# A change to a kernel

A Trainium2 kernel in raw Bass. Each change is traced through the code before it is run; then its result is given, and at the end why.

## The inputs

From the reference program:

~~~python
D_MODEL = 2048
BATCH = 1
SEQ = 256
DEPTH = 1
GRID_W = 64
CTX_LEN = 256
EPS = 1e-6
A_WIDTH = D_MODEL // 2
A_HEAD = 64
A_HEADS = A_WIDTH // A_HEAD
A_DECAY_RANK = 64
A_ICLR_RANK = 64
A_LN_EPS = 64e-5
B_WIDTH = D_MODEL // 2
B_HEADS = 4
B_KEY = B_WIDTH // 2
B_DK = B_KEY // B_HEADS
B_DV = B_WIDTH // B_HEADS
B_GATE_RANK = 16
B_GATE_NORM = 16.0
B_CHUNK = 64
IN_SIZES = (3 * A_WIDTH, A_WIDTH, 2 * A_DECAY_RANK, 2 * A_ICLR_RANK,
            B_KEY, B_KEY, B_WIDTH, B_WIDTH, 2 * B_GATE_RANK, D_MODEL, D_MODEL)
P_IN = 3 * A_WIDTH + A_WIDTH + 2 * A_DECAY_RANK + 2 * A_ICLR_RANK + 2 * B_KEY + 2 * B_WIDTH + 2 * B_GATE_RANK + 2 * D_MODEL
_first_inputs = first_inputs
_narrow_inputs = first_inputs
DEPTH_2 = 2
HEAD_DIM = 128
ROPE_THETA = 10000.0
NORM_EPS = 1e-6
A_HEADS_2 = 8
A_WIDTH_2 = A_HEADS_2 * HEAD_DIM
DIL_CONFIGS = ((128, 1), (512, 4), (2048, 16))
B_VDIM = 2 * HEAD_DIM
B_WIDTH_2 = B_HEADS * B_VDIM
Q_BLOCK = 128
C_HEADS = D_MODEL // HEAD_DIM
def setup_inputs(seed=0):
    out = dict(first_inputs(seed))
    for name, value in second_inputs(seed + 1).items():
        if name != "x":
            out[name + "_2"] = value
    return out
def setup_inputs(seed=0):
    import zlib
    import numpy as np
    out = dict(_drawn_inputs(seed))
    spreads = {}
    factors = {'norm_ab_2': 4.393, 'subln_ab_2': 8.0, 'norm_c_2': 8.0, 'final_norm_2': 2.84}
    for name, (base, spread) in spreads.items():
        noise = np.random.default_rng([zlib.crc32(name.encode()), seed]).standard_normal(out[name].shape)
        drawn = base * np.exp(spread * noise) if base else spread * noise
        out[name] = __import__('jax').numpy.asarray(drawn.astype(out[name].dtype))
    for name, factor in factors.items():
        out[name] = (out[name] * factor).astype(out[name].dtype)
    return out
~~~

## The kernel

This version passes the check below. Parts that the changes do not touch are left out, as marked.

~~~python
import itertools
import math
from contextlib import ExitStack
import concourse.bass as bass
from concourse import mybir
F32 = mybir.dt.float32
F32R = mybir.dt.float32r
ALU = mybir.AluOpType
ACT = mybir.ActivationFunctionType
AX = mybir.AxisListType
P = 128
T = 256
# ... lines 13 to 17 left out
C = 64
# ... lines 19 to 38 left out
NARROW = 32
# ... lines 40 to 61 left out
def build(nc, stream, narrow, xT, par, pair_par, gk_w, consts, consts2, outT):
    ctx = ExitStack()
    with ctx:
        def sb(name, cols, dt=F32, parts=P):
            return ctx.enter_context(nc.sbuf_tensor(name, [parts, cols], dt))
# ... lines 67 to 81 left out
        ps = ctx.enter_context(nc.psum_tensor("ps", [P, 8, 512], F32))
# ... lines 83 to 86 left out
            def wait(self, eng, value):
                eng.wait_ge(self.sem, value + self.base)
# ... lines 89 to 125 left out
        def split_hi(act, slot, s):
# ... lines 127 to 135 left out
            nc.scalar.activation(high, raw[slot], ACT.Copy).then_inc(hi_done, 1)
# ... lines 137 to 155 left out
        def parts_copy(act, held, bank):
            return nc.scalar.activation(held, ps[:, bank, T:], ACT.Copy)
        def parts_sum(dve, held, bank):
            return nc.vector.tensor_tensor(ps[:, bank, 0:T], ps[:, bank, 0:T], held, ALU.add)
        def mm_wide(pe, slot, s, bank, hl, k0, first, last, tile_ready=None):
# ... lines 161 to 173 left out
        both = slice(0, 2)
# ... lines 175 to 334 left out
        def act_row(act, q):
# ... lines 336 to 338 left out
            nc.scalar.activation(row[:, q % 2, :], ps[:, 1 - q % 2, 0:P], ACT.Copy).then_inc(s_row, 1)
# ... lines 340 to 367 left out
        def act_narrow(act, n):
            act.wait_ge(nraw_in[n], 16)
            nc.scalar.activation(nhi[:, n, 0:NW], nraw[n], ACT.Copy).then_inc(nhi_done, 1)
        def act_mod(act):
# ... lines 372 to 378 left out
            nc.scalar.activation(part, ps[:, 7, :], ACT.Copy).then_inc(s_part, 1)
# ... lines 380 to 423 left out
        def pe_lora(pe, kt):
# ... lines 425 to 430 left out
            cols = slice(NARROW * k, NARROW * k + P)
            nc.tensor.matmul(ps[:, 4, :], nhi[:, half, cols], ahi[:, :, kt, :], **ends[0])
            nc.tensor.matmul(ps[:, 4, :], nhi[:, half, cols], alo[:, :, kt, :], start=False, stop=False)
            ins = nc.tensor.matmul(ps[:, 4, :], nlo[:, half, cols], ahi[:, :, kt, :], **ends[1])
# ... lines 435 to 444 left out
        def act_lora(act):
# ... lines 446 to 452 left out
            nc.scalar.activation(LWA[:, 1, :], ps[:, 3, :], ACT.Copy).then_inc(s_lcp, 1)
# ... lines 454 to 458 left out
            for n in range(2):
                split_lo(pool, 2 * n, 2 * n)
                split_lo(pool, 2 * n + 1, 2 * n + 1)
                pool_narrow(pool, n)
        place = [0]
        def area(cols):
            a = place[0]
            place[0] += cols
            assert place[0] <= WORK, place[0]
            return W[:, a:a + cols]
        YA = area(KT // 2 * T).rearrange("p (k t) -> p k t", t=T)
        dd = "p (d t) -> p d t"
        turns = [area(1024).rearrange(dd, d=2) for _ in range(2)]
        halves = [area(512) for _ in range(2)]
        KA = area(1024).rearrange(dd, d=2)
        assert place[0] == KEYS_AT
        BE = area(1024).rearrange(dd, d=2)
        MB = area(1024).rearrange(dd, d=2)
        YY = area(1024).rearrange(dd, d=2)
        XT = area(1024).rearrange(dd, d=2)
        TA, CW = MB, YY
        YY5 = YY[:, 0, 0:T].rearrange("p (b t) -> p b t", b=2)
        MK = area(1024).rearrange(dd, d=2)
        BKR = area(1024)
        BKR5 = BKR.rearrange("p (h d b c t) -> p h b d c t", h=2, b=2, d=2, c=2)
        tok1 = area(1024)
        tok2 = area(1024)
        BT = tok1.rearrange("p (d c f) -> p d c f", d=2, c=4)
        KTK = tok2.rearrange("p (d c f) -> p d c f", d=2, c=4)
        VT = area(512).rearrange("p (c f) -> p c f", c=4)
        assert place[0] == SUMS_AT
        RR, UU = area(P), area(P)
        SD = area(P).rearrange(dd, d=2)
        ST = area(256).rearrange("p (b d v) -> p b d v", b=2, d=2)
        decays = [area(16).rearrange("p (q d) -> p q d", d=2) for _ in range(2)]
        kck = area(1024)
        kc, kkn = kck[:, 0:512], kck[:, 512:]
        rc, vc = area(256), area(512)
        zt, zs, bon, bonp = area(256), area(256), area(256), area(256)
        pad0 = area(396)
        padk = pad0.rearrange("p (y x) -> p y x", y=6)
        padr = area(396).rearrange("p (y x) -> p y x", y=6)
        padc = area(258)
        params = [area(NPP) for _ in range(2)]
        hpar = area(8)
        ysum, ydev, ytmp, yrs = (tok2[:, T * n:T * n + T] for n in range(4))
        kst_ = small[:, 64:68]
        one = cns[:, CN["one"]].rearrange("p (d t) -> p d t", d=2)
        merge = cns[:, CN["merge"]].rearrange("p (l d t) -> p l d t", l=4, d=2)
        last = cns[:, CN["last"]].rearrange("p (d t) -> p d t", d=2)
        strict = cns[:, CN["strict"]].rearrange("p (d t) -> p d t", d=2)
        incl = cns[:, CN["incl"]].rearrange("p (d t) -> p d t", d=2)
        eye = cns[:, CN["eye"]]
        keep = cns[:, CN["keep"]]
        ORDER = ((4, 5, 6, 7, 0, 1, 2, 3), (7, 6, 5, 4, 3, 2, 1, 0))
        LEVELS = 5
        names = ("pst_in:16 hp:3 pad_k:2 pad_v:2 pad_r:1 conv_k:12 conv_v:12 conv_r:9 kk:1 kksq:1 "
                 "nrm_mm:1 lnn:1 rsn:1 kkn_ok:1 lora_mm:4 tw_ok:2 ta_ok:2 logw:1 cw:2 exps:2 ar_ok:4 dec_ok:3 "
# ... lines 517 to 523 stand in the diff
        def pair_unit(j, n):
            return S_PAIR + j * U_PAIR + n
        def sp_pairs(sp):
            for i in range(PAIRS):
                if i < 2:
                    sp.dma_start(params[i], pair_par[i]).then_inc(R["pst_in"].sem, 16)
                for n in range(0 if i else 5, U_PAIR):
                    s = pair_unit(i, n)
                    sp.wait_ge(lo_done, s - RING + 1)
                    load_unit(sp, s % RING, U_BASE + s)
        def side(n):
            return slice(C * n, C * n + C)
        def quarter(n, d):
            return slice(C * n + H * d, C * n + H * d + H)
        def cell(h, a, b=0):
            o = (h * 4 + a * 2 + b) * C
            return slice(o, o + C)
        def chunk(c):
            return slice(C * c, C * c + C)
        H = C // 2
        def cell_x(d, h, a, e):
            o = (((h * 2 + a) * 2 + d) * 2 + e) * C
            return slice(o, o + C)
        def spaced(x, n):
            return x.rearrange("p (q g m) -> p q g m", g=16, m=1 << n)
        def halved(x, n, d):
            return x.rearrange("p (q two m) -> p q two m", two=2, m=1 << n)[:, :, d, :]
        def pieces(pe, s, out, sel, k0, per):
            high, low = parts_of(s)
            pe.wait_ge(lo_done, s + 1)
            for k in range(UK):
                mh, ml = ahi[:, sel, k0 + k, :], alo[:, sel, k0 + k, :]
                nc.tensor.matmul(out, high[:, k, :], mh, start=k0 + k == 0, stop=False)
                nc.tensor.matmul(out, high[:, k, :], ml, start=False, stop=False)
                ins = nc.tensor.matmul(out, low[:, k, :], mh, start=False, stop=k0 + k == KT - 1)
                if k == UK - 1:
                    ins.then_inc(unit_used, 1)
                if (k + 1) % per == 0:
                    yield
        def key_bank(j):
            return 1 if j else 5
        def proj(pe, j):
            def tile(n, out, sel, per):
                for u in range(2):
                    yield from pieces(pe, pair_unit(j, n + u), out, sel, UK * u, per)
            if j:
                R["pad_v"].wait(pe, 2 * j)
            else:
                pe.wait_ge(s_root, 1)
            yield from tile(0, ps[:, key_bank(j), :], both, 1)
            if j:
                R["bonp_ok"].wait(pe, j)
            yield from tile(2, ps[:, 0, 0:T], 0, 2)
            if j:
                R["pad_k"].wait(pe, 2 * j + 2)
            yield from tile(4, ps[:, 1, :], both, 1)
            R["lnn"].wait(pe, j + 1)
            yield from tile(6, ps[:, 0, 0:T], 0, 2)
        def gla_first(pe):
            R["pad_v"].wait(pe, 2 * PAIRS)
            for u in range(2):
                yield from pieces(pe, S_GLA + u, ps[:, 1, :], both, UK * u, 1)
            R["bonp_ok"].wait(pe, PAIRS)
            for n in range(2):
                for u in range(2):
                    yield from pieces(pe, S_GLA + 2 + 2 * n + u, ps[:, 0, T * n:T * n + T], 0, UK * u, 2)
            for u in range(2):
                yield from pieces(pe, S_GLA + 6 + u, ps[:, 2, :], both, UK * u, 1)
        def pe_lora_out(pe, j, a):
            for d in range(2):
                nc.tensor.matmul(ps[:, 6 + d, :], params[j % 2][side(d), PP_W2 + P * a:PP_W2 + P * a + P],
                                 LWA[side(d), a, :], start=True, stop=True).then_inc(R["lora_mm"].sem, 1)
        def head_sum(out, high, low):
            nc.tensor.matmul(out, headr, high, start=True, stop=False)
            return nc.tensor.matmul(out, headr, low, start=False, stop=True)
        def pe_knorm(pe, j):
            if not j:
                R["headr"].wait(pe, 1)
            R["ksl"].wait(pe, j + 1)
            R["pad_r"].wait(pe, j + 1)
            head_sum(ps[:, 0, :], key_hi, key_lo).then_inc(R["nrm_mm"].sem, 1)
        def both_ways(q):
            for d in range(2):
                c = ORDER[d][q]
                for h in range(2):
# ... lines 609 to 616 stand in the diff
            def fill(n):
                for _ in range(n):
                    next(feed, None)
            def square(left, right, bank):
                for d in range(2):
                    for c in range(8):
                        for h in range(2):
                            ins = nc.tensor.matmul(ps[side(c % 2), bank + h, cell(d, c // 4, c // 2 % 2)],
                                                   left[side(h), d, chunk(c)], right[side(h), d, chunk(c)],
                                                   start=True, stop=True)
                return ins
            def keys(h):
                for d in range(2):
                    for c in range(8):
                        ins = nc.tensor.matmul(ps[side(c % 2), 7, cell(d, c // 4, c // 2 % 2)],
                                               KA[side(h), d, chunk(c)], AL[side(h), d, chunk(c)], start=True, stop=True)
                ins.then_inc(R["prod_k"].sem, 1)
            def queries(h):
                for kind, vec in enumerate((BE, KA)):
                    for d in range(2):
                        for c in range(4):
                            o = ((d * 2 + kind) * 2 + c // 2) * C
                            ins = nc.tensor.matmul(ps[side(c % 2), 7, o:o + C], vec[side(h), d, chunk(c)],
                                                   RHO[side(h), d, chunk(c)], start=True, stop=True)
                ins.then_inc(R["prod_q"].sem, 1)
            def merged(lv, d):
                for h, a, e, b in cells():
                    o = (h * 2 + a) * H
                    ins = nc.tensor.matmul(ps[side(e), 2 + 2 * d + b, o:o + H], MB[side(b), d, cell(h, a, e)],
                                           halved(X[side(b), cell_x(d, h, a, e)], lv, d), start=True, stop=True)
                ins.then_inc(R["y_mm"].sem, 1)
            def merged_last():
                for h, a, e, b, d in itertools.product(range(2), repeat=5):
                    o, m, x = (h * 2 + a) * H, cell(h, a, e).start + H * (1 - d), cell_x(d, h, a, e).start + H * d
                    p = quarter(b, d)
                    ins = nc.tensor.matmul(ps[quarter(e, 1 - d), 2 + b, o:o + H], MB[p, d, m:m + H], X[p, x:x + H],
                                           start=True, stop=True)
                ins.then_inc(R["y_mm"].sem, 1)
            def grown(lv, d):
                for h, a, b, e in cells():
                    y = ((b * 2 + h) * 2 + a) * H
                    ins = nc.tensor.matmul(spaced(ps[side(b), 2 + 2 * d + e, :], lv)[:, :, h * 2 + a, :],
                                           XT[side(e), d, cell(h, a, b)],
                                           YY[side(e), d, y:y + H].rearrange("p (q m) -> p q m", m=1 << lv),
                                           start=True, stop=True)
                ins.then_inc(R["x_mm"].sem, 1)
            def grown_last():
                for h, a, b, e, d in itertools.product(range(2), repeat=5):
                    o, y = ((h * 2 + a) * 2 + b) * H, (h * 2 + a) * H
                    x = cell(h, a, b).start + H * (1 - d)
                    p = quarter(e, 1 - d)
                    ins = nc.tensor.matmul(ps[quarter(e, d), 4, o:o + H], YY5[p, b, y:y + H], XT[p, d, x:x + H],
                                           start=True, stop=True)
                ins.then_inc(R["xtf_mm"].sem, 1)
            def turn_tiles(lv):
                R["xt_ev"].wait(pe, i * 10 + 2 * lv - 2)
                if lv == 2 and i:
                    R["lnv"].wait(pe, i)
                for d, t, b in itertools.product(range(2), range(4), range(2)):
                    o, x = C * (4 * d + t), P * (t * 2 + d)
                    ins = nc.tensor.transpose(ps[:, (6, 0)[b], o:o + C], X[side(b), x:x + P], ident[side(b), side(b)])
# ... lines 678 to 690 left out
            def to_tokens(lv):
                if lv == 1:
                    turned(BE[:, 0, :]).then_inc(R["bt_mm"].sem, 1)
                elif lv == 2:
                    R["ev_mk"].wait(pe, i * 2 + 1)
                    turned(BE[:, 1, :]).then_inc(R["bt_mm"].sem, 1)
                elif lv == 3:
                    R["ev_mk"].wait(pe, i * 2 + 2)
                    turned(KA[:, 0, :]).then_inc(R["kt_mm"].sem, 1)
                elif lv == 4:
                    R["ev_q"].wait(pe, i * 2 + 1)
                    turned(KA[:, 1, :]).then_inc(R["kt_mm"].sem, 1)
                else:
                    R["ev_q"].wait(pe, i * 2 + 2)
                    R["conv_v"].wait(pe, i * 12 + 12)
                    turned(vc).then_inc(R["vt_mm"].sem, 1)
            def products(lv):
                if lv == 1:
                    R["bt_ok"].wait(pe, i * 2 + 1)
                    keys(0)
                elif lv == 2:
                    R["bt_ok"].wait(pe, i * 2 + 2)
                    keys(1)
                elif lv == 3:
                    R["kt_ok"].wait(pe, i * 2 + 1)
                    R["rho_ok"].wait(pe, i + 1)
                    queries(0)
                elif lv == 4:
                    R["kt_ok"].wait(pe, i * 2 + 2)
                    queries(1)
            R["be_ok"].wait(pe, i + 1)
            R["ar_ok"].wait(pe, i * 4 + 4)
            square(BE, AL, 2).then_inc(R["prod_b"].sem, 1)
            fill(1)
            square(AL, BE, 4).then_inc(R["prod_a"].sem, 1)
            fill(2)
            pe.addr_align(256, offset=100, max_nops=0)
            R["ka_ok"].wait(pe, i + 1)
            R["zc"].wait(pe, i + 1)
            if i:
                R["ml"].wait(pe, i)
                head_sum(ps[:, 0, 0:T], sum_hi, sum_lo).then_inc(R["mean_mm"].sem, 1)
            fill(2)
            R["ev_mb"].wait(pe, i * 2 + 2)
            for lv in range(1, LEVELS):
                for d in range(2):
                    if lv == 1:
                        R["ev_x"].wait(pe, i * 2 + d + 1)
                    else:
                        R["x_up"].wait(pe, i * 8 + (lv - 2) * 2 + d + 1)
                    merged(lv, d)
                if lv == 1:
                    turn(lv, 0)
                else:
                    turn_tiles(lv)
                fill(1)
                to_tokens(lv)
                if lv == 1:
                    turn(lv, 1)
                    if i:
                        R["dsq"].wait(pe, i)
                        head_sum(ps[:, 0, T:], sum_hi, sum_lo).then_inc(R["var_mm"].sem, 1)
                fill(1)
                R["xt_ev"].wait(pe, i * 10 + lv * 2)
                for d in range(2):
                    R["y_ev"].wait(pe, i * 9 + (lv - 1) * 2 + d + 1)
                    grown(lv, d)
                products(lv)
            fill(1)
            R["x_up"].wait(pe, i * 8 + 8)
            merged_last()
            turn_tiles(LEVELS)
            to_tokens(LEVELS)
            fill(2)
            R["xt_ev"].wait(pe, i * 10 + 10)
            R["bl"].wait(pe, i + 1)
            head_sum(ps[:, 0, 0:T], sum_hi, sum_lo).then_inc(R["bonus_mm"].sem, 1)
            R["y_ev"].wait(pe, i * 9 + 9)
            grown_last()
        def pe_scan(pe, i, feed):
            j = i + 1
            AL, RHO = turns[i % 2], halves[i % 2].rearrange(dd, d=2)
            def fill(n):
                for _ in range(n):
                    next(feed, None)
# ... lines 776 to 783 stand in the diff
            if j < PAIRS:
                R["hp"].wait(pe, j * 3 + 3)
                pe_lora_out(pe, j, 0)
            for q in range(8):
                old = ST[:, q % 2]
                if q:
                    R["taken"].wait(pe, i * 7 + q)
                    R["st_ok"].wait(pe, i * 13 + 2 * q - 1)
                    for d, h, tile, b, a, e, cols in both_ways(q):
# ... lines 793 to 807 stand in the diff
                        ins = nc.tensor.matmul(ps[side(h), 6 + d, cols], old[side(h), d], RHO[side(h), d, cols],
# ... lines 809 to 817 stand in the diff
                    pe_lora_out(pe, j, 1)
                R["u_ev"].wait(pe, i * 8 + q + 1)
                if q < 7:
                    for d, h, tile, b, a, e, cols in both_ways(q):
# ... lines 822 to 833 stand in the diff
                        ins.then_inc(R["out_mm"].sem, 1)
                if q == 2 and j < PAIRS:
                    pe_knorm(pe, j)
                fill(fills[q][2])
        def pe_pairs(pe, first):
            for _ in range(2):
                next(first)
            R["hp"].wait(pe, 3)
            pe.wait_ge(s_lcp, 1)
            pe_lora_out(pe, 0, 0)
            for _ in range(4):
                next(first)
            pe.wait_ge(s_lcp, 2)
            R["tw_ok"].wait(pe, 2)
            pe_lora_out(pe, 0, 1)
            for _ in range(14):
                next(first)
            pe_knorm(pe, 0)
            for _ in first:
                pass
            for i in range(PAIRS):
                feed = proj(pe, i + 1) if i + 1 < PAIRS else gla_first(pe)
                pe_inverse(pe, i, feed)
                pe_scan(pe, i, feed)
            return feed
        def image(bank):
            return ps[:, bank, 0:T].rearrange("p (y x) -> p y x", y=4)
        def act_hi(act, j, n):
            s = pair_unit(j, n)
            split_hi(act, s % RING, s)
        def act_tanh_w(act, j):
            if j:
                R["xtf"].wait(act, j * 2)
            for d in range(2):
                R["lora_mm"].wait(act, j * 4 + d + 1)
                nc.scalar.activation(turns[j % 2][:, d, :], ps[:, 6 + d, :], ACT.Tanh, bias=hpar[:, d:d + 1],
                                     scale=0.5).then_inc(R["tw_ok"].sem, 1)
        def act_tanh_a(act, j):
            for d in range(2):
                R["lora_mm"].wait(act, j * 4 + 2 + d + 1)
                nc.scalar.activation(TA[:, d, :], ps[:, 6 + d, :], ACT.Tanh, bias=hpar[:, 2 + d:3 + d],
                                     scale=0.5).then_inc(R["ta_ok"].sem, 1)
        def act_pad_k(act, j):
            act.wait_ge(unit_used, pair_unit(j, 2))
            if j:
                R["conv_v"].wait(act, j * 12)
            nc.scalar.activation(padk[:, 1:5, 1:65], image(key_bank(j)), ACT.Copy).then_inc(R["pad_k"].sem, 1)
            nc.scalar.activation(padc[:, 1:257], ps[:, key_bank(j), T:], ACT.Copy).then_inc(R["pad_k"].sem, 1)
        def act_pad_r(act, j):
            act.wait_ge(unit_used, pair_unit(j, 4))
            if j:
                R["conv_r"].wait(act, j * 9)
            nc.scalar.activation(padr[:, 1:5, 1:65], image(0), ACT.Copy).then_inc(R["pad_r"].sem, 1)
        def act_pad_v(act, j):
            act.wait_ge(unit_used, pair_unit(j, 6))
            R["conv_k"].wait(act, j * 12 + 12)
            nc.scalar.activation(padk[:, 1:5, 1:65], image(1), ACT.Copy).then_inc(R["pad_v"].sem, 1)
            nc.scalar.activation(padc[:, 1:257], ps[:, 1, T:], ACT.Copy).then_inc(R["pad_v"].sem, 1)
        def act_exp_neg(act, j):
            R["cw"].wait(act, j * 2 + 2)
            if j:
                R["kt_mm"].wait(act, 2 * j)
# ... lines 896 to 899 left out
        def act_ksq(act, j):
# ... lines 901 to 905 left out
            nc.scalar.activation(key_hi, halves[j % 2], ACT.Copy).then_inc(R["ksh"].sem, 1)
        def act_ysum(act, i):
            R["out_mm"].wait(act, i + 1)
            nc.scalar.activation(ysum, ps[:, 6, 0:T], ACT.Copy).then_inc(R["ys1"].sem, 1)
# ... lines 910 to 918 left out
        def act_var_ln(act, i, bank=0):
# ... lines 920 to 924 left out
        def act_inverse(act, i):
            def turned(lv, n):
                R["t_mm"].wait(act, i * 10 + (lv - 1) * 2 + n + 1)
                if lv == 1:
                    nc.scalar.activation(XT[:, n, :], ps[:, 6, :], ACT.Copy).then_inc(R["xt_ev"].sem, 1)
                else:
                    out = XT.rearrange("p d (c b t) -> p (d c) b t", b=2, t=C)[:, :, n, :]
                    nc.scalar.activation(out, ps[:, (6, 0)[n], :].rearrange("p (c t) -> p c t", t=C), ACT.Copy)\
                        .then_inc(R["xt_ev"].sem, 1)
            def token_beta(d):
                R["bt_mm"].wait(act, i * 2 + d + 1)
                nc.scalar.activation(tok1[:, 512 * d:512 * d + 512], ps[:, 7, :], ACT.Copy).then_inc(R["bt_ok"].sem, 1)
            def token_key(d):
                R["kt_mm"].wait(act, i * 2 + d + 1)
                nc.scalar.activation(tok2[:, 512 * d:512 * d + 512], ps[:, 7, :], ACT.Copy).then_inc(R["kt_ok"].sem, 1)
# ... lines 940 to 942 left out
            R["z_ok"].wait(act, i)
            nc.scalar.activation(zt, ps[:, 0, 0:T], ACT.Copy).then_inc(R["zc"].sem, 1)
            if i:
                R["ys_ok"].wait(act, i)
                nc.scalar.activation(sum_hi, ysum, ACT.Copy).then_inc(R["mh"].sem, 1)
                act_hi(act, i + 1, 3)
                R["dev_ok"].wait(act, i)
                nc.scalar.activation(sum_hi, ydev, ACT.Square, scale=0.125).then_inc(R["vh"].sem, 1)
            else:
                R["ev_x"].wait(act, 2)
                act_hi(act, 1, 1)
                act_hi(act, 1, 2)
            turned(1, 0)
            turned(1, 1)
            token_beta(0)
            if i:
                act_var_ln(act, i - 1)
                act_var_exp(act, i - 1)
            else:
                act_hi(act, 1, 3)
            turned(2, 0)
            turned(2, 1)
            R["bon_ok"].wait(act, i + 1)
            nc.scalar.activation(sum_hi, bon, ACT.Copy).then_inc(R["bh"].sem, 1)
            token_beta(1)
            turned(3, 0)
            turned(3, 1)
            R["pair_done"].wait(act, i)
            if 1 <= i < PAIRS - 1:
                act.dma_start(params[(i + 1) % 2], pair_par[i + 1]).then_inc(R["pst_in"].sem, 16)
            if i == PAIRS - 1:
                R["ar_ok"].wait(act, 4 * PAIRS)
                R["kd2"].wait(act, PAIRS)
                act.dma_start(gkw_all[0:32, :], gk_w.rearrange("r d n -> r (d n)")).then_inc(G["gw_in"].sem, 16)
            token_key(0)
            act_hi(act, i + 1, 4)
            turned(4, 0)
            turned(4, 1)
            token_key(1)
            R["zc"].wait(act, i + 1)
            nc.scalar.activation(zs, zt, ACT.Tanh, scale=0.5).then_inc(R["tz"].sem, 1)
            turned(5, 0)
            R["vt_mm"].wait(act, i + 1)
            nc.scalar.activation(VT, ps[:, 7, :].rearrange("p (c f) -> p c f", c=4), ACT.Copy).then_inc(R["vt_ok"].sem, 1)
            turned(5, 1)
        def act_scan(act, i):
            j = i + 1
            def rhs(q):
                R["rhs_mm"].wait(act, i * 8 + q + 1)
                nc.scalar.activation(RR.rearrange("p (h v) -> p h v", h=2), ps[:, 2:4, 0:C], ACT.Copy)\
                    .then_inc(R["rhs_ev"].sem, 1)
                if 0 < q < 7:
                    kept(q)
            def kept(q):
                R["st_ok"].wait(act, i * 13 + 2 * q - 1)
                for d in range(2):
                    nc.scalar.activation(SD[:, d, :], ST[:, q % 2, d, :], ACT.Copy, scale=decays[i % 2][:, q, d:d + 1])\
# ... lines 1000 to 1006 stand in the diff
                    rhs(q)
                    solved(q)
                    if q % 2 == 0:
                        act_hi(act, j, 5 + q // 2)
                return
            rhs(0)
            act_pad_k(act, j)
            solved(0)
            act_tanh_w(act, j)
            rhs(1)
            act_hi(act, j, 5)
            solved(1)
            act_tanh_a(act, j)
            rhs(2)
            act_ksq(act, j)
            solved(2)
            act_pad_r(act, j)
            act_hi(act, j, 6)
            rhs(3)
            act_norm_ln(act, j)
            solved(3)
            act_norm_exp(act, j)
            act_exp_neg(act, j)
            rhs(4)
            act_exp(act, j)
            solved(4)
            act_hi(act, j, 7)
            rhs(5)
            act_hi(act, j + 1, 0)
            solved(5)
            rhs(6)
            act_pad_v(act, j)
            solved(6)
            act_hi(act, j + 1, 1)
            rhs(7)
            act_hi(act, j + 1, 2)
            solved(7)
        def act_pairs(act):
            R["pad_zero"].wait(act, 3)
            act_pad_k(act, 0)
            act_tanh_w(act, 0)
            act_hi(act, 0, 5)
            nc.scalar.activation(LG[:, :], ps[0:32, 4, :], ACT.Copy).then_inc(s_lcp, 1)
            act_exp_neg(act, 0)
            act_tanh_a(act, 0)
            act_exp(act, 0)
            act_hi(act, 0, 6)
            act_pad_r(act, 0)
            act_hi(act, 0, 7)
            act.wait_ge(s_masks, 16)
            nc.scalar.activation(headr, headw, ACT.Copy).then_inc(R["headr"].sem, 1)
            act_ksq(act, 0)
            R["kconst"].wait(act, 3)
            act_norm_ln(act, 0)
            act_norm_exp(act, 0)
            act_hi(act, 1, 0)
            act_pad_v(act, 0)
# ... lines 1064 to 1132 left out
        def dve_conv_v(dve, j):
            if j:
                R["vt_mm"].wait(dve, j)
# ... lines 1136 to 1147 left out
        def dve_beta(dve, j):
            R["kkn_ok"].wait(dve, j + 1)
            R["ta_ok"].wait(dve, j * 2 + 2)
            if j:
                R["bt_mm"].wait(dve, 2 * j)
# ... lines 1153 to 1202 left out
        def dve_ydev(dve, i, bank=0):
# ... lines 1204 to 1222 left out
        def dve_inverse(dve, i, conv_v):
# ... lines 1224 to 1298 left out
            for d, rows in enumerate((last[:, 1, C - 1:C], last[:, 0, 0:1])):
                xt = halved(XT[:, d, :], LEVELS, 1 - d)
# ... lines 1301 to 1304 left out
        def dve_scan(dve, i):
# ... lines 1306 to 1308 left out
            def state(q):
                R["s_mm"].wait(dve, i * 7 + q + 1)
                if q == 0:
                    nc.vector.tensor_tensor(ST[:, 1], ps[:, 4:6, 0:C],
                                            decays[i % 2][:, 0, :].unsqueeze(2).broadcast_to([P, 2, C]), ALU.mult)\
                        .then_inc(R["st_ok"].sem, 1)
                else:
                    R["kept"].wait(dve, i * 12 + 2 * q)
                    for d in range(2):
                        nc.vector.scalar_tensor_tensor(ST[:, (q + 1) % 2, d, :], ps[:, 4 + d, 0:C],
                                                       decays[i % 2][:, q, d:d + 1], SD[:, d, :], ALU.mult, ALU.add)\
                            .then_inc(R["st_ok"].sem, 1)
# ... lines 1321 to 1405 left out
        names = ("gw_in=16 gw_ok:2 gk_mm:2 vf_ok:2 gabs:2 gexp:1 gln:1 gl1:2 gl2:1 gc:2 dif:2 eq:1 ekn:1 eks:1 dec:2 "
                 "qd_ok:1 ki_ok:1 ks_ok:1 att_mm:1 at_ok:2 vt_mm:1 vt_ok:1 kst_mm:1 kst_ok:1 ds_mm:4 "
                 "suf:4 st_ok:8 o_step:3 o_mm:1 tz:2 z_ok:2 sq:1 ms_mm:1 lns:1 rs:1 y1:2 head_done:1 const=6")
# ... lines 1409 to 1422 left out
        def y_high(act, n):
            k = Y_PARTS[n]
            nc.scalar.activation(ahi[:, 1, k, :], y16[:, k, :], ACT.Copy).then_inc(M["yhi"].sem, 1)
# ... lines 1426 to 1450 left out
        def pe_gla(pe, feed):
            for i in range(GH):
# ... lines 1453 to 1459 left out
                else:
# ... lines 1461 to 1463 left out
                    G["st_ok"].wait(pe, 8 * i)
# ... lines 1465 to 1485 left out
                ins.then_inc(G["vt_mm"].sem, 1)
# ... lines 1487 to 1494 left out
                G["vt_ok"].wait(pe, i + 1)
# ... lines 1496 to 1499 left out
                for m in range(2):
                    for d in range(2):
                        for c in range(2):
                            o = m * T + P * c
                            nc.tensor.matmul(ps[:, 0, o:o + P], VTG[:, c, m * P:m * P + P], AT[:, d, c],
                                             start=m == 0 and d == 0 and c == 0, stop=False, skip_group_check=True)
# ... lines 1506 to 1511 left out
                def addition(q):
                    if q >= 5:
                        G["st_ok"].wait(pe, i * 8 + 2 * (q - 4))
# ... lines 1515 to 1522 left out
                for q in range(4, 8):
                    if q < 6:
                        addition(q + 1)
                    G["st_ok"].wait(pe, i * 8 + 2 * (q - 3))
                    for d in range(2):
                        c = ORDER[d][q]
                        for m in range(2):
                            o = m * T + C * c
                            ins = nc.tensor.matmul(ps[:, 0, o:o + C], SG[:, q % 2, d, m * P:m * P + P],
                                                   QD[:, d, C * c:C * c + C], start=False, stop=q == 7 and d == 1,
                                                   skip_group_check=True)
# ... lines 1534 to 1542 left out
        def act_gla(act):
            for i in range(GH):
# ... lines 1545 to 1548 left out
                def values(n):
                    act.wait_ge(unit_used, S_GLA + i * U_GLA + (2, 10)[n])
                    if i:
                        G["vt_mm"].wait(act, i)
                    nc.scalar.activation(VF[:, 512 * n:512 * n + 512], ps[:, (1, 3)[n], :], ACT.Copy).then_inc(G["vf_ok"].sem, 1)
# ... lines 1554 to 1598 left out
                G["vt_mm"].wait(act, i + 1)
                nc.scalar.activation(VTG.rearrange("p c f -> p (c f)"), ps[:, 5:7, :].rearrange("p b n -> p (b n)"),
                                     ACT.Copy).then_inc(G["vt_ok"].sem, 1)
                G["kst_mm"].wait(act, i + 1)
                nc.scalar.activation(KST.rearrange("p d c f -> p (d c f)"), ps[:, 2:4, :].rearrange("p b n -> p (b n)"),
                                     ACT.Copy).then_inc(G["kst_ok"].sem, 1)
# ... lines 1605 to 1629 left out
        def dve_gla(dve):
# ... lines 1631 to 1635 left out
            for i in range(GH):
# ... lines 1637 to 1693 left out
                for q in range(3, 7):
# ... lines 1695 to 1697 left out
                    for d in range(2):
# ... lines 1699 to 1701 left out
                        if q == 3:
                            nc.vector.tensor_copy(new, add).then_inc(G["st_ok"].sem, 1)
                        else:
                            G["st_ok"].wait(dve, i * 8 + 2 * (q - 4) + d + 1)
                            nc.vector.scalar_tensor_tensor(new, SG[:, q % 2, d, :], DEC[:, d, c:c + 1], add,
                                                           ALU.mult, ALU.add).then_inc(G["st_ok"].sem, 1)
# ... lines 1708 to 1737 left out
        def varea(cols):
            a = vplace[0]
            vplace[0] += cols
            assert vplace[0] <= 5648, vplace[0]
            return V[:, a:a + cols]
# ... lines 1743 to 1747 left out
        def pe_merge(pe):
            G["z_ok"].wait(pe, 2 * GH)
            G["st_ok"].wait(pe, GH * 8)
# ... lines 1751 to 1767 left out
        def act_merge(act):
            with act.Fori(0, KT // 2) as i:
# ... lines 1770 to 1772 left out
                for n in range(2):
# ... lines 1774 to 1790 left out
                    nc.scalar.activation(mhi[:, bass.ds(2 * i + n, 1), :].rearrange("p a t -> p (a t)"), mx[:, n, :],
                                         ACT.Copy).then_inc(M["mhi"].sem, 1)
# ... lines 1793 to 1860 left out
        S = {}
# ... lines 1862 to 1983 left out
        def darea(cols):
            a = dplace[0]
            dplace[0] += cols
            assert dplace[0] <= 8192, dplace[0]
            return VD[:, a:a + cols]
# ... lines 1989 to 2079 left out
        def head_phase(name, base, heads, maskname, y0, out, ready, scale, pe_between, residual):
            A = counts(name, ("copy:4 part:4 rot:4 t2:2 t1:2 qk:2 s_mm sm mx nm p rc pn pt_mm pt_ok vf vt_mm vt_ok o_mm zs tz "
                                                 "zz y yhi done xr"), heads)
            mask = cns2[:, CN2[maskname]]
            def pe_(pe):
# ... lines 2085 to 2088 left out
                def body(i, more):
# ... lines 2090 to 2093 left out
                    nc.tensor.matmul(ps[:, 3, P:3 * P], qk[:, P:T], qk[:, T:], start=True, stop=True)\
                        .then_inc(A["s_mm"].sem, 1)
# ... lines 2096 to 2100 left out
                    ins.then_inc(A["vt_mm"].sem, 1)
# ... lines 2102 to 2107 left out
                    A["vt_ok"].wait(pe, i + 1)
# ... lines 2109 to 2122 left out
            def act_(act):
                with act.Fori(0, heads) as i:
# ... lines 2125 to 2127 left out
                    for b in range(2):
# ... lines 2129 to 2132 left out
                        for h in range(2):
                            nc.scalar.activation(ps[64 * h:64 * h + 64, b, T:], ps[64 - 64 * h:128 - 64 * h, b, 0:T], ACT.Copy)\
# ... lines 2135 to 2148 left out
                    A["vt_mm"].wait(act, i + 1)
                    nc.scalar.activation(vt.rearrange("p c f -> p (c f)"), ps[:, 5, 0:T], ACT.Copy).then_inc(A["vt_ok"].sem, 1)
                    A["pt_mm"].wait(act, i + 1)
                    nc.scalar.activation(pt, ps[:, 4, 0:3 * P], ACT.Copy).then_inc(A["pt_ok"].sem, 1)
# ... lines 2153 to 2156 left out
                    nc.scalar.activation(ahi[:, 1, bass.ds(i + y0, 1), :].rearrange("p a t -> p (a t)"), yv, ACT.Copy)\
                        .then_inc(A["yhi"].sem, 1)
                    hi(9, 10)
            def dve_(dve):
                def body(i, first=False):
# ... lines 2162 to 2180 left out
                    A["s_mm"].wait(dve, i + 1)
# ... lines 2182 to 2231 left out
        def diff_phase(name, base, heads, y0, scale):
            names = ("copy:8 part:8 rot:8 t2:4 t1:4 qk:4 s_mm:2 sm:2 mx:4 nm:4 p:4 rc:1 rl:1 pn:4 pd:2 pt_mm:1 pt_ok:1 vf:1 vt_mm:1 "
                     "vt_ok:1 o_mm:1 zs:1 tz:1 zz:1 sq:1 ms_mm:1 lns:1 rs:1 y1:1 y2:2 yhi:1 done:1")
# ... lines 2235 to 2239 left out
            def pe_(pe):
                def unit(i, k, k0):
                    mm_wide(pe, (base + k) % RING, i * U_DIFF + (base + k), 0, acts[:, :, 0], k0, k0 == 0, k0 > 0)
                def body(i, more):
# ... lines 2244 to 2254 left out
                    for b in range(2):
                        q, k = qk2[:, 0, b * T:b * T + T], qk2[:, 1, b * T:b * T + T]
                        nc.tensor.matmul(ps[:, 4 + b, 0:P], q[:, 0:P], k[:, 0:P], start=True, stop=True)
                        nc.tensor.matmul(ps[:, 4 + b, P:3 * P], q[:, P:], k, start=True, stop=True)\
                            .then_inc(B["s_mm"].sem, 1)
# ... lines 2260 to 2266 left out
                    ins.then_inc(B["vt_mm"].sem, 1)
# ... lines 2268 to 2273 left out
                    B["vt_ok"].wait(pe, i + 1)
# ... lines 2275 to 2294 left out
            def act_(act):
                with act.Fori(0, heads) as i:
# ... lines 2297 to 2299 left out
                    def turned(n):
# ... lines 2301 to 2304 left out
                        for h in range(2):
                            nc.scalar.activation(ps[64 * h:64 * h + 64, n, T:], ps[64 - 64 * h:128 - 64 * h, n, 0:T], ACT.Copy)\
# ... lines 2307 to 2331 left out
                    B["vt_mm"].wait(act, i + 1)
                    nc.scalar.activation(vt2.rearrange("p c f -> p (c f)"), ps[:, 7, :], ACT.Copy)\
                        .then_inc(B["vt_ok"].sem, 1)
# ... lines 2335 to 2337 left out
                    nc.scalar.activation(pt, ps[:, 6, 0:3 * P], ACT.Copy).then_inc(B["pt_ok"].sem, 1)
# ... lines 2339 to 2352 left out
                    nc.scalar.activation(ahi[:, 1, bass.ds(2 * i + y0, 2), :].rearrange("p a t -> p (a t)"), yv2, ACT.Copy)\
                        .then_inc(B["yhi"].sem, 1)
                    hi(18)
            def dve_(dve):
                with dve.Fori(0, heads) as i:
# ... lines 2358 to 2369 left out
                    for b in range(2):
                        B["s_mm"].wait(dve, 2 * i + b + 1)
# ... lines 2372 to 2531 left out
    earlier = np.where(back == 0, s < t, s > t)
# ... lines 2533 to 2629 left out
~~~

## The check

Each version is built for the chip and then run in the instruction-level simulator with its race detector on. The run must end, and the outputs must be finite and agree with the reference within bounds. A version can fail by a data race, a semaphore race, a deadlock, NaN or inf, wrong values, a read of memory that it has not written, or a refusal by the build. The simulator fills memory that was never written with NaN and refuses most reads of bytes that still belong to an earlier tile.

## Change 1, to the kernel above

~~~diff
--- before.py
+++ after.py
@@ -517,7 +517,7 @@
                  "be1:1 be_ok:1 kd:1 kd2:1 ka_ok:1 rho_ok:1 bon1:1 bon_ok:1 zc:1 tz:1 z_ok:1 bonus_mm:1 bonp_ok:1 "
                  "prod_b:1 prod_a:1 prod_k:2 prod_q:2 ev_mb:2 ev_x1:2 ev_x:2 ev_mk:2 ev_q:2 "
                  "t_mm:10 xt_ev:10 y_mm:9 y_ev:9 x_mm:8 x_up:8 xtf_mm:1 xtf:2 "
-                 "bt_mm:2 kt_mm:2 vt_mm:1 bt_ok:2 kt_ok:2 vt_ok:1 rhs_mm:8 rhs_ev:8 u_mm:8 u_ev:8 s_mm:7 st_ok:13 "
+                 "bt_mm:2 kt_mm:2 vt_mm:1 bt_ok:2 kt_ok:2 vt_ok:1 rhs_mm:8 rhs_ev:8 u_mm:8 kv_mm:7 u_ev:8 s_mm:7 st_ok:13 "
                  "kept:12 rho_mm:4 taken:7 out_mm:1 ys1:1 ys_ok:1 mean_mm:1 dev_ok:1 dsq:1 var_mm:1 lnv:1 rsv:1 y1:1 y2:1 pair_done:1 "
                  "kconst=3 pad_zero=3 headr=1 ksh:1 ksl:1 mh=7 ml=7 vh=7 ysq=7 bh:1 bl:1")
         R = counts("r", names, PAIRS)
@@ -609,8 +609,8 @@
                     yield d, h, c // 2, c % 2, c // 4, c // 2 % 2, chunk(c)
         def cells():
             return itertools.product(range(2), range(2), range(2), range(2))
-        FILL = ((2, 1, 1),) * 7 + ((2, 2, 0),)
-        FILL_LAST = ((1, 1, 0),) * 8
+        FILL = ((2, 0, 2),) * 7 + ((2, 2, 0),)
+        FILL_LAST = ((1, 0, 1),) * 8
         def pe_inverse(pe, i, feed):
             AL, RHO = turns[i % 2], halves[i % 2].rearrange(dd, d=2)
             X = turns[1 - i % 2].rearrange("p d t -> p (d t)")
@@ -776,8 +776,13 @@
             def taken_in(q):
                 for d, h, tile, b, a, e, cols in both_ways(q):
                     ins = nc.tensor.matmul(ps[side(e), 2 + h, 0:C], MK[side(b), d, cell(h, a, e)], VT[side(b), tile, side(h)],
-                                           start=True, stop=q == 0, skip_group_check=True)
+                                           start=True, stop=False, skip_group_check=True)
                 return ins
+            def keys_in(q):
+                for d, h, tile, b, a, e, cols in both_ways(q):
+                    ins = nc.tensor.matmul(ps[side(h), 4 + d, 0:C], KTK[side(b), d, tile, side(h)], VT[side(b), tile, side(h)],
+                                           start=True, stop=False, skip_group_check=True)
+                ins.then_inc(R["kv_mm"].sem, 1)
             fills = FILL if j < PAIRS else FILL_LAST
             R["vt_ok"].wait(pe, i + 1)
             taken_in(0).then_inc(R["rhs_mm"].sem, 1)
@@ -793,15 +798,20 @@
                         ins = nc.tensor.matmul(ps[side(e), 2 + h, 0:C], AL[side(h), d, cols], old[side(h), d],
                                                start=False, stop=True, skip_group_check=True)
                     ins.then_inc(R["rhs_mm"].sem, 1)
+                if 0 < q < 7:
+                    keys_in(q)
                 fill(fills[q][0])
                 if q == 4 and j < PAIRS:
                     R["ta_ok"].wait(pe, j * 2 + 2)
-                R["rhs_ev"].wait(pe, i * 8 + q + 1)
                 if q == 0:
                     R["xtf"].wait(pe, i * 2 + 2)
+                    keys_in(q)
+                R["rhs_ev"].wait(pe, i * 8 + q + 1)
+                if q < 7:
+                    R["kv_mm"].wait(pe, i * 7 + q + 1)
                 for d, h, tile, b, a, e, cols in both_ways(q):
-                    ins = nc.tensor.matmul(ps[side(b), 2 + h, C:2 * C], XT[side(e), d, cell(h, a, b)], RR[side(e), side(h)],
-                                           start=True, stop=True)
+                    ins = nc.tensor.matmul(ps[side(b), 5, C + C * h:2 * C + C * h], XT[side(e), d, cell(h, a, b)], RR[side(e), side(h)],
+                                           start=q == 7, stop=True, skip_group_check=True)
                 ins.then_inc(R["u_mm"].sem, 1)
                 if q >= 4:
                     for d, h, tile, b, a, e, cols in both_ways(q):
@@ -809,9 +819,12 @@
                                                start=q == 4, stop=False, skip_group_check=True)
                     ins.then_inc(R["rho_mm"].sem, 1)
                 if q < 7:
+                    taken_in(q + 1).then_inc(R["taken"].sem, 1)
+                if q >= 4:
+                    R["rho_mm"].wait(pe, i * 4 + q - 3)
                     for d, h, tile, b, a, e, cols in both_ways(q):
-                        nc.tensor.matmul(ps[side(h), 4 + d, 0:C], KTK[side(b), d, tile, side(h)], VT[side(b), tile, side(h)],
-                                         start=True, stop=False, skip_group_check=True)
+                        nc.tensor.matmul(ps[side(h), 6 + d, cols], VT[side(b), tile, side(h)], BKR5[side(b), h, 1, d, tile],
+                                         start=False, stop=False, skip_group_check=True)
                 fill(fills[q][1])
                 if q == 1 and j < PAIRS:
                     R["tw_ok"].wait(pe, j * 2 + 2)
@@ -822,12 +835,8 @@
                         ins = nc.tensor.matmul(ps[side(h), 4 + d, 0:C], BT[side(b), d, tile, side(h)], UU[side(b), side(h)],
                                                start=False, stop=True, skip_group_check=True)
                     ins.then_inc(R["s_mm"].sem, 1)
-                    taken_in(q + 1).then_inc(R["taken"].sem, 1)
                 if q >= 4:
-                    R["rho_mm"].wait(pe, i * 4 + q - 3)
                     for d, h, tile, b, a, e, cols in both_ways(q):
-                        nc.tensor.matmul(ps[side(h), 6 + d, cols], VT[side(b), tile, side(h)], BKR5[side(b), h, 1, d, tile],
-                                         start=False, stop=False, skip_group_check=True)
                         ins = nc.tensor.matmul(ps[side(h), 6 + d, cols], UU[side(b), side(h)], BKR5[side(b), h, 0, d, tile],
                                                start=False, stop=q == 7, skip_group_check=True)
                     if q == 7:
@@ -1000,7 +1009,7 @@
                         .then_inc(R["kept"].sem, 1)
             def solved(q):
                 R["u_mm"].wait(act, i * 8 + q + 1)
-                nc.scalar.activation(UU.rearrange("p (h v) -> p h v", h=2), ps[:, 2:4, C:2 * C], ACT.Copy)\
+                nc.scalar.activation(UU, ps[:, 5, C:3 * C], ACT.Copy)\
                     .then_inc(R["u_ev"].sem, 1)
             if j == PAIRS:
                 for q in range(8):
~~~

### Trace

1. The hunks, in order.
   - `names`: adds `kv_mm:7`.
   - `FILL` and `FILL_LAST`: one feed step moves from position 1 to position 2.
   - `taken_in`: `stop` is now always False.
   - `keys_in(q)`: new, KTK by VT into banks 4 and 5, columns 0:C, `start=True`.
   - Calls: `keys_in` runs before `rhs_ev` is waited for, with a `kv_mm` wait after.
   - The u product moves from banks 2 and 3, columns C:2C, to bank 5, columns C:3C, with `start=q == 7`.
   - `taken_in(q + 1)` and the VT by BKR5 products move ahead of the `u_ev` wait.
   - `solved` reads `ps[:, 5, C:3 * C]` into UU.

2. Count of `kv_mm`. `keys_in` ends in one increment and runs for q = 0 (inside `if q == 0`) and for q = 1..6 (`if 0 < q < 7`), so 7 per pair. The wait is `i * 7 + q + 1`: 1 at i=0,q=0; 4 at q=3; 7 at q=6; 8 at i=1,q=0. Each is met by an increment already issued on the PE. How `counts` spends semaphores is left out, and the total cannot be formed; the R list has about 91 names.

3. Rows written per trip. `both_ways` gives c = 4 and 7 at q=0, so b = 0 and 1, e = 0 and 1. At q=3: c = 7 and 4, b = 1 and 0, e = 1 and 0. At q=7: c = 3 and 0, again opposite b and e. So each (side(b), h) cell of u is written once per trip, and each (h, d) cell of keys once.

4. Does u with `start=False` add to the previous trip's u? Bank 5 is cleared by `keys_in` at d=1: h=0 writes partitions 0-63 and h=1 writes 64-127, each with `start=True`. By the Trainium skill's PSUM page, such a matmul clears the bits of the whole 2 KiB bank on the quadrants it writes. All four quadrants of bank 5 are therefore clear outside columns 0:C. The u products land on C:3C with clear bits and overwrite. They leave the bits of 0:C set, so `BT` by UU with `start=False` adds onto the key product as intended. Had u used `start=True` for q<7, it would have broken that sum; it does not.

5. At q=7 nothing clears the bank beforehand, and u has `start=True`. The h=1 matmul clears bits of h=0's cell but not its data. No sum is open in bank 5 (the last s_mm is q=6), so the values stand.

6. Is bank 5 still being read when `keys_in(q)` writes? DVE `state(q-1)` reads banks 4 and 5. It posts 1 at q-1=0 and two each later, so 2q-1 in all; the PE waits `i * 13 + 2 * q - 1` before `keys_in(q)`: 1 at q=1, 7 at q=4, 11 at q=6. At q=7 the wait is 13, so u's write also follows state(6). ACT's read in `solved(q-1)` is covered by the `u_ev` wait of the previous trip. For q=0, `grown_last` wrote bank 4 and DVE takes it from there; `R["xtf"].wait(pe, i * 2 + 2)` stands ahead of `keys_in(q)`. Earlier bank 4 and 5 contents were taken before `x_up` 8 and `y_ev` 9, both waited for. That holds.

7. Does anything write bank 5 while ACT reads u? After u_mm the PE issues rho (banks 6, 7), `taken_in` (2, 3), VT by BKR5 (6, 7), possibly lora (6, 7), then waits `u_ev`. Only then does `BT` write bank 5. DVE reads it after s_mm. The feed uses bank 1 (`key_bank(j)` for j>0) and bank 0. No collision appears.

8. `taken_in(q + 1)` earlier: it overwrites columns 0:C of banks 2 and 3. ACT's only visible read there is `rhs(q)`, and `rhs_ev` q+1 was waited for before u. The old reason to wait for `u_ev`, u in the same banks, is gone. `rhs(q+1)` waits for rhs_mm q+2. `taken` still gets 7 per pair and is waited for before the `AL` products.

9. Row tiles: the skill warns of two PE writes from different row tiles in one bank and quadrant. `keys_in` uses rows side(b), u rows side(e), both in bank 5. The `kv_mm` wait separates them, as the increment sits on the last key matmul and matmuls complete in order. Within u, d=0 and d=1 use different row tiles but disjoint partition halves, side(b). `BT` rows side(b) follow `u_ev`. VT by BKR5 after rho is held by `rho_mm` at i*4+q-3, moved along with it; values 1 to 4 for q=4..7. It and the UU by BKR5 products share row side(b). Clean.

10. Operands of the moved reads. KTK is tok2, written by ACT under `kt_ok`, waited for to 2 in `products`; `ysum` reuses tok2 only after `out_mm`. VT is behind `vt_ok`. BKR's writer is left out, but `ev_q` to 2 was already waited for in `to_tokens`. UU by `solved`: source column C+C*h+v matches UU's side(h), shape 128 by 128. Legal for ACT from PSUM.

11. Feed deadlock? proj has 16+8+16+8 = 48 steps; the inverse takes 5+8+1+2 = 16, and the scan 7*4+4 = 32, same as before. Position 0 of trip q starts at step 17+4q, where every feed wait falls (17, 21, 25, 33, 41, 45). Units end at multiples of 4, reached at position 2 in both versions for q<7. So no ACT wait on `unit_used` sees a unit finish in a different slot.

12. `FILL_LAST`: 16 steps from 17 to 32. Unit ends 20, 24, 28, 32 now fall after `u_ev` of q = 1, 3, 5, 7. ACT's `act_hi` follows solved(0), (2), (4), (6). If hi(5) needed unit 2, rhs(1) would be stuck behind step 20 in the old version too, as the PE waits rhs_ev before it. Needing unit 1, then 2, 3, 4 (ends in inverse, q=1, 3, 5) is met in time. Bank 2 of `gla_first` begins at step 33, after the scan.

13. `taken_in(0)` no longer closes: `rhs(0)` reads columns whose only matmul has `stop=False`. The skill says last_mm has no effect and a synchronised partial read is allowed. The products carry `skip_group_check=True`. Likewise ACT reads u in bank 5 while columns 0:C are open, but u itself stops. Whether the simulator objects to an unclosed read is not stated; a small doubt remains.

14. Next pair: `square(AL, BE, 4)` writes banks 4 and 5 after `u_ev` of q=7, waited for on every trip. RR and UU are overwritten only after rhs_mm and u_mm of the next trip, behind their readers in PE order.

15. Weighing. No fault is found on the printed lines. The riskiest new access is u written with `start=False` into bank 5 beside the open key sum; it is closed by `keys_in`'s `start=True` on both halves plus `R["kv_mm"].wait(pe, i * 7 + q + 1)`. The remaining risks are the unclosed read at q=0 and the unseen semaphore total. The forecast is a pass.

Verdict before the run: it passes the check (chance of passing: 82 in 100).

### Result

The version passed the check. It also gave the right result on a Trainium2 chip.

## Why change 1 passed

A near version failed with a data race:

~~~text
PsumBankConflict: PSUM bank conflict (core 0): PE WRITE(ps) and the earlier Activation READ(ps) both use PSUM bank 2, partitions 0-31, and nothing orders them: the earlier instruction is Activation instruction #114 and engine PE is only synchronized with Activation instructions through #111.
Prior Instruction I-1359 : ACT Activation wait:S[r_u_mm]>=2 out=[dt.float32@W_set+14976:[[20000, 128], [1, 128]]] in=[dt.float32@ps_set+1088:[[4096, 128], [512, 2], [1, 64]], 0, 1, 0] func=ActivationFunctionType.Copy  update:S[r_u_ev]++1
[cut]
~~~

From that version to this one (the hunks that bear on the fault; 2 others are left out):

~~~diff
--- before.py
+++ after.py
@@ -794,13 +799,18 @@
                                                start=False, stop=True, skip_group_check=True)
                     ins.then_inc(R["rhs_mm"].sem, 1)
+                if 0 < q < 7:
+                    keys_in(q)
                 fill(fills[q][0])
                 if q == 4 and j < PAIRS:
                     R["ta_ok"].wait(pe, j * 2 + 2)
-                R["rhs_ev"].wait(pe, i * 8 + q + 1)
                 if q == 0:
                     R["xtf"].wait(pe, i * 2 + 2)
+                    keys_in(q)
+                R["rhs_ev"].wait(pe, i * 8 + q + 1)
+                if q < 7:
+                    R["kv_mm"].wait(pe, i * 7 + q + 1)
                 for d, h, tile, b, a, e, cols in both_ways(q):
-                    ins = nc.tensor.matmul(ps[side(b), 2 + h, C:2 * C], XT[side(e), d, cell(h, a, b)], RR[side(e), side(h)],
-                                           start=True, stop=True)
+                    ins = nc.tensor.matmul(ps[side(b), 5, C + C * h:2 * C + C * h], XT[side(e), d, cell(h, a, b)], RR[side(e), side(h)],
+                                           start=q == 7, stop=True, skip_group_check=True)
                 ins.then_inc(R["u_mm"].sem, 1)
                 if q >= 4:
@@ -810,8 +820,4 @@
                     ins.then_inc(R["rho_mm"].sem, 1)
                 if q < 7:
-                    for d, h, tile, b, a, e, cols in both_ways(q):
-                        nc.tensor.matmul(ps[side(h), 4 + d, 0:C], KTK[side(b), d, tile, side(h)], VT[side(b), tile, side(h)],
-                                         start=True, stop=False, skip_group_check=True)
-                    R["u_mm"].wait(pe, i * 8 + q + 1)
                     taken_in(q + 1).then_inc(R["taken"].sem, 1)
                 if q >= 4:
@@ -1004,5 +1010,5 @@
             def solved(q):
                 R["u_mm"].wait(act, i * 8 + q + 1)
-                nc.scalar.activation(UU.rearrange("p (h v) -> p h v", h=2), ps[:, 2:4, C:2 * C], ACT.Copy)\
+                nc.scalar.activation(UU, ps[:, 5, C:3 * C], ACT.Copy)\
                     .then_inc(R["u_ev"].sem, 1)
             if j == PAIRS:
~~~

The change issues `taken_in(q + 1)` before `R["u_ev"].wait(pe, i * 8 + q + 1)`, so the PE writes banks 2 and 3 while ACT may still be in `solved(q)`. That is safe because the u product now goes to `ps[side(b), 5, C + C * h:2 * C + C * h]` and `solved` reads `ps[:, 5, C:3 * C]`. The other reader of banks 2 and 3, `rhs(q)`, is covered by `R["rhs_ev"].wait(pe, i * 8 + q + 1)`.

The near version kept u in banks 2 and 3. It had only `R["u_mm"].wait(pe, i * 8 + q + 1)` before `taken_in(q + 1)`, which orders the PE behind its own product, not behind ACT's read. The message names ACT's copy waiting for `r_u_mm`>=2 at `ps_set+1088`, which is bank 2, column 64: `solved(0)` of pair 0. The PE write is likely `taken_in(1)`. In the starting kernel that call stood behind the `u_ev` wait.

Bank 5 also holds the open key sum. The skill's zero-region rule keeps u right there: `keys_in` clears the bits with `start=True`, u with `start=False` overwrites its own columns, and `BT` by `UU` still adds onto the keys. Before u, `R["kv_mm"].wait(pe, i * 7 + q + 1)` separates the different row tiles.

The trace in hindsight. The forecast was right. Steps 7 and 8 decided it: nothing writes bank 5 before `u_ev`, and the earlier `taken_in` meets only `rhs(q)`, already waited for. Step 15 ranked the bank 5 accumulation as riskiest, while the near run broke at the access of step 8. Recounted: 7 `kv_mm` per pair, 91 names, 16 feed steps in the inverse and 32 in the scan, or 16 for the last pair. Step 7's feed banks omit bank 2 of `gla_first`, which step 12 places from feed step 33, after the scan. The pass settles the doubts on the unclosed read in step 13 and the semaphore total in step 2. Steps 2, 6, 10, 11 and 12 lean partly on left-out lines; step 12's unit order was a supposition.

To carry over. When a PE write is moved ahead of the wait for another engine's read, check every PSUM bank that read touches, not only its columns. A wait on the PE's own product does not order that reader.
